# A change to a kernel

A Trainium2 kernel in raw Bass. Each change is traced through the code before it is run; then its result is given, and at the end why.

## The inputs

From the reference program:

~~~python
D_MODEL = 1024
BATCH = 1
SEQ = 1024
DEPTH = 1
PLE_DIM = 256
D_POOL = D_MODEL // 2
POOL_WINDOWS = (2, 4, 8, 16)
N_POOL_GROUPS = len(POOL_WINDOWS)
POOL_GROUP_DIM = D_POOL // N_POOL_GROUPS
SB_HEADS = 8
SB_HEAD_DIM = 64
D_SB = SB_HEADS * SB_HEAD_DIM
Q_BLOCK = 128
D_FF = ((8 * D_MODEL // 3 + 255) // 256) * 256
D_IN = D_POOL + 3 * D_SB + 2 * D_MODEL
RMS_EPS = 1e-6
A_HEADS = 8
A_HEAD_DIM = 64
A_WIDTH = A_HEADS * A_HEAD_DIM
DECAY_LORA = 64
ICLR_LORA = 64
DECAY_SCALE = 0.6065306597
GN_EPS = 64e-5
B_HEADS = 8
QK_NOPE_DIM = 64
QK_ROPE_DIM = 32
V_HEAD_DIM = 64
Q_LORA_RANK = 256
KV_LORA_RANK = 128
B_WIDTH = B_HEADS * V_HEAD_DIM
ROPE_THETA = 10000.0
NORM_EPS = 1e-6
N_BRANCHES = 2
SHIFT_COLS = 3 * A_WIDTH + DECAY_LORA + ICLR_LORA
IN_COLS = SHIFT_COLS + A_WIDTH + Q_LORA_RANK + KV_LORA_RANK + QK_ROPE_DIM + B_WIDTH + N_BRANCHES * D_MODEL
_drawn_inputs = setup_inputs
def setup_inputs(seed=0):
    out = dict(first_inputs(seed))
    for name, value in second_inputs(seed + 1).items():
        if name != "x":
            out[name + "_2"] = value
    return out
def setup_inputs(seed=0):
    import zlib
    import numpy as np
    out = dict(_drawn_inputs(seed))
    spreads = {}
    factors = {'pool_scale': 3.754,
     'norm_ple': 8.0,
     'b_gate_2': 8.0,
     'k_k_2': 48.2,
     'gn_bias_2': 57.728,
     'g_q_2': 8.0,
     'g_kv_2': 7.702,
     'w0_2': 3.371,
     'w_decay_up_2': 6.325,
     'w_iclr_up_2': 2.88,
     'k_a_2': 8.0,
     'gn_gain_2': 8.0}
    for name, (base, spread) in spreads.items():
        noise = np.random.default_rng([zlib.crc32(name.encode()), seed]).standard_normal(out[name].shape)
        drawn = base * np.exp(spread * noise) if base else spread * noise
        out[name] = __import__('jax').numpy.asarray(drawn.astype(out[name].dtype))
    for name, factor in factors.items():
        out[name] = (out[name] * factor).astype(out[name].dtype)
    return out
~~~

## The kernel

This version passes the check below. Parts that the changes do not touch are left out, as marked.

~~~python
from contextlib import ExitStack
import numpy as np
import concourse.bass as bass
from concourse import mybir
F32 = mybir.dt.float32
F32R = mybir.dt.float32r
BF16 = mybir.dt.bfloat16
I32 = mybir.dt.int32
ACT = mybir.ActivationFunctionType
ALU = mybir.AluOpType
AX = mybir.AxisListType
P = 128
D = 1024
S = 1024
HALF = 512
KT = D // P
# ... lines 17 to 20 left out
WINDOWS = (2, 4, 8, 16)
PAIRS = 4
HD = 64
FF = 2816
FF_TILES = FF // P
FF_CHUNKS = (7, 8, 7)
FF_PAIRS = FF_TILES // 2
QUARTER = KT // 2
# ... lines 29 to 42 left out
for _name, _width in (("ident", P), ("mean", P), ("headsum", P),
                      ("sb_mask", P), ("mla_mask", P), ("mean_eps", P), ("pair_ident", HD), ("strict_t", HD),
                      ("incl_t", HD), ("lev0", HD), ("lev0_t", HD), ("lev1", HD), ("lev2", HD), ("lev3", HD),
                      ("lev4", HD), ("lev5", HD), ("rope_sum", P), ("pool_count", 64), ("reset", HALF),
                      ("rope", 8)):
# ... lines 48 to 52 left out
for _name, _width in (("norm_mix", 8), ("norm_ffn", 8), ("norm_ple", 8), ("norm_final", 8), ("pool_scale", 4),
                      ("g_pre", 8), ("g_post", 8), ("b_gate", 16), ("mu", 13), ("w0", 4), ("a0", 4), ("k_k", 4),
                      ("k_a", 4), ("r_k", 4), ("gn_gain", 4), ("gn_bias", 4), ("g_q", 2), ("g_kv", 1)):
    VEC[_name] = _at
    _at += _width
N_VEC = _at
BLK = {"pool": 0}
TILE = {"pool": 0}
def _stage(name, after, blocks, tiles):
    BLK[name] = BLK[after] + blocks
# ... lines 63 to 67 left out
_stage("down", "ffn", 4 * FF_PAIRS, 2 * 5 * 2 * FF_PAIRS)
_stage("ple", "down", KT * len(FF_CHUNKS), KT * len(FF_CHUNKS))
_stage("mla", "ple", 10, 16)
_stage("rwkv", "mla", 4 + 2 * 4, 4 + 5 * 4)
_stage("merge2", "rwkv", 2 + 4 * 8, 2 + 10 * 4)
_stage("out2", "merge2", 8, 16)
_stage("end", "out2", 8, 0)
# ... lines 75 to 81 stand in the diff
    def __init__(self, nc, ctx):
        self.nc, self.ctx, self.sems = nc, ctx, {}
        self.ahead, self.half, self.row = {}, {}, {}
    def sem(self, name):
        name = SHARED[name][0] if name in SHARED else name
        if name not in self.sems:
            self.sems[name] = self.ctx.enter_context(self.nc.semaphore(name))
        return self.sems[name]
    def at(self, name, offset, shape, dt=F32):
        return self.nc.alloc_sbuf_tensor_at(name, [P, *shape], dt, offset=offset)
def shared_wait(k, engine, name, n):
    engine.wait_ge(k.sem(name), n + SHARED[name][1])
def layout(nc, ctx):
    k = Core(nc, ctx)
    kb = 1024
    W = 16512
    K = W + 24 * kb
    H = K + 10 * kb
    X = H + 64 * kb
    C = X + 32 * kb
    V = C + 64 * kb
    k.w_raw = k.at("w_raw", W, [2, SUB, P])
# ... lines 104 to 135 left out
    k.sb_e = k.at("sb_e", X + 12 * kb, [S])
    k.sb_f = k.at("sb_f", X + 16 * kb, [FAILS, S])
    k.sb_vt = k.at("sb_vt", V + 4 * kb, [S])
# ... lines 139 to 155 stand in the diff
    k.p_raw = k.at("p_raw", C + 16 * kb, [2, S])
    k.p_hi = k.at("p_hi", C, [2, S], F32R)
    k.p_lo = k.at("p_lo", C + 8 * kb, [2, S], F32R)
# ... lines 159 to 193 left out
    at = X + 3 * 4128
# ... lines 195 to 214 left out
    at = C + 12 * kb
# ... lines 216 to 236 left out
    at = V + 2 * kb
# ... lines 238 to 241 left out
    k.dps = nc.alloc_psum_tensor("dps", [P, 2, S], F32)
# ... lines 243 to 251 left out
def dense(k, pe, blk, slot, sub, rhs_hi, rhs_lo, n_k, pair, use, done, rows=P, ready=None,
          first=True, last=True, split=2, freed=None, halves=(0, 1)):
    pe.wait_ge(k.sem("w_split"), blk + split)
    if first:
        pe.wait_ge(k.sem(f"pair{pair}_out"), use + 1)
# ... lines 257 to 266 left out
    if done is not None:
        mm.then_inc(k.sem(done), 1)
    return mm
def dense_part(k, pe, blk, slot, pair, use, done, lo, hi, freed=None):
    if lo == 0:
        pe.wait_ge(k.sem("w_split"), blk + 2)
        pe.wait_ge(k.sem(f"pair{pair}_out"), use + 1)
# ... lines 274 to 280 left out
    if hi == 6 * KT:
        mm.then_inc(k.sem(done), 1)
# ... lines 283 to 285 left out
    pe.wait_ge(k.sem("sumsq_done"), KT * (norm + 1) + 2)
# ... lines 287 to 289 left out
    mm.then_inc(k.sem("stat_done"), 1)
# ... lines 291 to 300 left out
def split_dve(k, dve, fill, n, gain=None, src=None):
# ... lines 302 to 308 left out
    ins.then_inc(k.sem("h_lo_done"), 1)
def square_wait(k, act, norm, n):
    act.wait_ge(k.sem("sumsq_done"), n + (KT * norm + 1))
def square_act(k, act, norm, n, sq, waited=False):
    if not waited:
        square_wait(k, act, norm, n)
    if not isinstance(n, int) and not waited:
        fixed_wait(k, act)
    k.nc.scalar.activation(sq, one(k.x, n), ACT.Square).then_inc(k.sem("sq_done"), 1)
def sumsq_begin(k, dve, norm):
    if norm:
        dve.wait_ge(k.sem("stat_done"), norm)
    k.nc.vector.memset(norm_sums(k, norm)[0][:, :], 0.0).then_inc(k.sem("sumsq_zero"), 1)
    dve.wait_ge(k.sem("sumsq_zero"), norm + 1)
def sumsq_dve(k, dve, norm, n, sq):
    dve.wait_ge(k.sem("sumsq_done"), n + (KT * norm + 2))
    dve.wait_ge(k.sem("sq_done"), n + (KT * norm + 1))
    sums = norm_sums(k, norm)[0][:, :]
    k.nc.vector.tensor_tensor(sums, sums, sq, ALU.add).then_inc(k.sem("sumsq_done"), 1)
def inv_act(k, act, norm):
    act.wait_ge(k.sem("stat_done"), norm + 1)
    k.nc.scalar.activation(norm_sums(k, norm)[1][:, :], k.aps[:, 0:2, :].rearrange("p a b -> p (a b)"), ACT.Sqrt,
                           bias=EPS).then_inc(k.sem("std_done"), 1)
def inv_dve(k, dve, norm):
    dve.wait_ge(k.sem("std_done"), norm + 1)
    k.nc.vector.reciprocal(k.inv[:, :], norm_sums(k, norm)[1][:, :]).then_inc(k.sem("inv_done"), 1)
    dve.wait_ge(k.sem("inv_done"), norm + 1)
# ... lines 336 to 338 left out
def entry_act(k, act, x_t):
    for q, (lo, hi) in enumerate(X_PARTS):
        act.dma_start(k.x[:, lo:hi, :], x_t[:, lo:hi, :]).then_inc(k.sem(f"x_loaded{q}"), 16)
# ... lines 342 to 350 left out
def raw_act(k, act, g):
    act.wait_ge(k.sem("blk_done"), BLK["pool"] + g + 1)
    act.wait_ge(k.sem("u_zero"), 1)
    k.nc.scalar.activation(k.u_pad[g][:, 16:], k.dps[:, g % 2, :], ACT.Copy).then_inc(k.sem(f"pair{g % 2}_out"), 1)
# ... lines 355 to 378 left out
def pool_group_dve(k, dve, g):
    v = k.nc.vector
    w, u_pad, sums = WINDOWS[g], k.u_pad[g], sum(range(g + 1)) + g + 1
    dve.wait_ge(k.sem("const_loaded"), 16)
    dve.wait_ge(k.sem(f"pair{g % 2}_out"), g // 2 + 2)
    v.tensor_tensor(u_pad[:, 16:], u_pad[:, 16:], k.inv[:, :], ALU.mult).then_inc(k.sem("win_done"), 1)
    dve.wait_ge(k.sem("win_done"), sums)
    src, reach, step = u_pad, 1, 1
    while step < w:
        dst = k.win[0] if src is not k.win[0] else k.win[1]
# ... lines 389 to 391 left out
        dve.wait_ge(k.sem("win_done"), sums)
        src, step = dst, 2 * step
# ... lines 394 to 405 left out
def pool_act(k, act):
# ... lines 407 to 412 left out
    for own, across in (HEADS, HEADS[::-1]):
        k.nc.scalar.activation(k.sb_mask_x[across, :], k.const[own, slice(*CONST["sb_mask"])], ACT.Copy).then_inc(k.sem("masks_done"), 1)
# ... lines 415 to 426 left out
SMALL = HALF // P
# ... lines 428 to 435 left out
def turned_after(s):
    upto = lambda s: s - (3 if s < N_UNITS and UNITS[s][1] < SMALL else 2) if s >= 0 else -1
    done = max([upto(r) for r in range(s)], default=-1)
# ... lines 439 to 461 left out
def sb_result_pe(k, pe, i):
# ... lines 463 to 465 left out
    mm.then_inc(k.sem("sb_ot_done"), 1)
def sb_pair_pe(k, pe, i, before):
    mul, ident = k.nc.tensor.matmul, const(k, "ident")
    blk, use = i * 4 + BLK["sb"], i * 2 + TILE["sb"] // 2
    part = (rows(k.h_hi), rows(k.h_lo), KT)
# ... lines 471 to 489 left out
    def scores(u):
# ... lines 491 to 498 left out
        near = w // 2 if b >= SMALL else w
# ... lines 500 to 514 left out
        u, first, n = TURNS[g]
# ... lines 516 to 522 left out
        u, first, n = TURNS[g]
# ... lines 524 to 539 left out
    far = dense(k, pe, blk + n_k, slot_k, 2, behind(k.h_hi, 2), behind(k.h_lo, 2), KT - 2, 0, use + 1, None, first=False, halves=(1,))
    far.then_inc(k.sem("blk_done"), KT // 2 - n_k)
# ... lines 542 to 560 left out
def sb_pair_dve(k, dve, i, before):
# ... lines 562 to 564 left out
    def branch():
        dve.wait_ge(k.sem("sb_ya_hi_done"), i + 1)
# ... lines 567 to 570 left out
    dve.wait_ge(k.sem("blk_done"), blk + n_v)
# ... lines 572 to 579 left out
    dve.wait_ge(k.sem("blk_done"), blk + n_q)
# ... lines 581 to 598 left out
            dve.wait_ge(k.sem("blk_done"), blk + 4)
# ... lines 600 to 606 left out
def sb_result_act(k, act, i):
    act.wait_ge(k.sem("sb_ot_done"), i + 1)
    fixed_wait(k, act)
    k.nc.scalar.activation(one(k.yb_hi, i), k.aps[:, 0:2, :].rearrange("p a b -> p (a b)"), ACT.Copy).then_inc(k.sem("sb_yb_hi_done"), 1)
def sb_pair_act(k, act, i, before):
    a = k.nc.scalar
    def copy(g):
        u, first, n = TURNS[g]
# ... lines 615 to 621 left out
    def branch():
# ... lines 623 to 625 left out
            act.wait_ge(k.sem("blk_done"), i * 4 + (BLK["sb"] + 1))
            fixed_wait(k, act)
        a.activation(one(k.ya_hi, i), k.dps[:, 1, :], ACT.Copy, scale=vec(k, "pool_scale", i)).then_inc(k.sem("sb_ya_hi_done"), 1)
# ... lines 629 to 671 left out
def merge_dve(k, dve, blk0, use0):
    v = k.nc.vector
    def gates(i, j):
        blk = i * 6 + (blk0 + 3 * j)
        for g in range(2):
            dve.wait_ge(k.sem("blk_done"), blk + (g + 1))
            v.tensor_tensor(k.tmp[g][:, :], k.dps[:, g, :], k.inv[:, :], ALU.mult).then_inc(k.sem(f"pair{g}_out"), 1)
    def branches(i, j, between=lambda: None):
# ... lines 680 to 684 left out
        dve.wait_ge(k.sem("blk_done"), blk + 3)
# ... lines 686 to 703 left out
def merge_act(k, act, use0, bias):
    with act.Fori(0, KT // 2) as i:
        for j in range(2):
            for g in range(2):
                act.wait_ge(k.sem(f"pair{g}_out"), i * 4 + (use0[g] + 2 * j + 2))
# ... lines 709 to 713 left out
    act.wait_ge(k.sem("blk_done"), blk_end)
# ... lines 715 to 717 left out
def out_pe(k, pe):
    def tile(i, j, freed=None):
        dense(k, pe, i * 2 + (BLK["out"] + j), j, 0, rows(k.h_hi), rows(k.h_lo), KT, j, i + TILE["out"] // 2, "blk_done",
              ready=("h_lo_done", KT) if j == 0 else None, freed=freed)
    with pe.Fori(0, KT // 2 - 1) as i:
        for j in range(2):
            tile(i, j)
    tile(KT // 2 - 1, 0)
    tile(KT // 2 - 1, 1, "out_h_free")
# ... lines 727 to 750 stand in the diff
def out_added(k, engine, n):
    engine.wait_ge(k.sem(f"pair{n % 2}_out"), n // 2 + TILE["out"] // 2 + 2)
def x_half(k, n, late):
    return k.x[:, n, late * HALF:(late + 1) * HALF]
def op_dve(k, dve, *steps):
    v = k.nc.vector
    for step in steps:
        name, q = step[:-1], int(step[-1])
        near, far = vec(k, "norm_ffn", q), vec(k, "norm_ffn", q + QUARTER)
        if name.endswith("lo"):
            op = name[:-2]
            hi, lo = op_tile(k, op, q)
            op_act_wait(k, dve, f"{op}hi{q}")
            if op[0] == "b":
                x, gain = (x_half(k, q, 0), near) if op == "b11" else (x_half(k, q + QUARTER, int(op == "b22")), far)
                ins = v.scalar_tensor_tensor(lo, x, gain, hi.bitcast(F32), ALU.mult, ALU.subtract)
            else:
                if op == "t2" or op == "t1" and q < QUARTER - 1:
                    op_dve_wait(k, dve, f"{'n4' if op == 't2' else 't2'}{q}")
                ins = v.tensor_tensor(lo, op_whole(k, op, q), hi.bitcast(F32), ALU.subtract)
        elif name == "d":
            out_added(k, dve, q if q < QUARTER - 1 else 5)
            ins = v.tensor_tensor(op_whole(k, "t1", q), x_half(k, q, 1), x_half(k, q, 0), ALU.subtract)
        else:
            out = op_whole(k, name, q)
            op_free(k, dve, q)
            out_added(k, dve, q + QUARTER)
            if name == "t2":
                op_act_wait(k, dve, f"t1{q}")
                less = op_whole(k, "t1", q)
            elif name == "n4":
                op_act_wait(k, dve, f"f{q}")
                op_dve_wait(k, dve, f"t2{q}")
                shared_wait(k, dve, "x_spilled0", 16)
                less = op_whole(k, "t2", q)
            else:
                op_act_wait(k, dve, f"f{q}")
                less = out
            ins = v.scalar_tensor_tensor(out, x_half(k, q + QUARTER, int(name != "n4")), far, less, ALU.mult, ALU.subtract)
        ins.then_inc(k.sem("op_lo"), 1)
def op_act(k, act, *steps):
    a = k.nc.scalar
    for step in steps:
        name, q = step[:-1], int(step[-1])
        near, far = vec(k, "norm_ffn", q), vec(k, "norm_ffn", q + QUARTER)
        if name.endswith("hi"):
            op = name[:-2]
            hi, lo = op_tile(k, op, q)
            if op == "b11":
                out_added(k, act, q)
                ins = a.activation(hi, x_half(k, q, 0), ACT.Copy, scale=near)
            elif op[0] == "b":
                op_free(k, act, q)
                out_added(k, act, q + QUARTER)
                ins = a.activation(hi, x_half(k, q + QUARTER, int(op == "b22")), ACT.Copy, scale=far)
            else:
                if op == "t1":
                    op_act_wait(k, act, f"t1{q}")
                else:
                    op_dve_wait(k, act, f"{op}{q}")
                ins = a.activation(hi, op_whole(k, op, q), ACT.Copy)
        elif name == "t1":
            op_dve_wait(k, act, f"d{q}")
            ins = a.activation(op_whole(k, "t1", q), op_whole(k, "t1", q), ACT.Copy, scale=near)
        else:
            op_free(k, act, q)
            ins = a.activation(op_whole(k, "t3", q), x_half(k, q, 1), ACT.Copy, scale=near)
        ins.then_inc(k.sem("op_hi"), 1)
# ... lines 819 to 828 stand in the diff
        add(n)
        if n < 3:
            op_dve(k, dve, f"d{n}")
        squared(n)
# ... lines 833 to 849 stand in the diff
    for n in range(KT - 1):
        square(n)
        if n < 3:
            op_act(k, act, f"b11hi{n}", f"t1{n}", f"t1hi{n}")
# ... lines 854 to 881 stand in the diff
    return p * (2 * each) + (each * g + n)
def ff_product_wait(k, engine, p, g, j):
    if j < 6:
        shared_wait(k, engine, "ff_product", ff_at(p, g, 6, j + 1))
    else:
        engine.wait_ge(k.sem("blk_done"), ff_at(p, g, 2, BLK["ffn"] + 2))
def ff_raw_wait(k, engine, p, g, s):
    engine.wait_ge(k.sem(f"w_loaded{s}"), ff_at(p, g, 16, BLK["ffn"] // 2 * 16 + 16))
def ff_raw(k, f, far):
    return k.w_raw[:, f, far * QUARTER:(far + 1) * QUARTER, :]
def ff_product_pe(k, pe, p, g, j, opening=False):
    if j == 0:
        pe.wait_ge(k.sem("pair0_out"), FF_USE if opening else ff_at(p, g, 5, FF_USE - 5))
    elif j == 1 and opening:
        pe.wait_ge(k.sem("pair1_out"), FF_USE)
    elif j in (3, 5):
        pe.wait_ge(k.sem("pair0_out"), ff_at(p, g, 5, FF_USE + (1 if j == 3 else 2)))
    if j < 6:
        shared_wait(k, pe, "ff_lo", ff_at(p, g, 6, j + 1))
# ... lines 901 to 904 left out
    for q in range(QUARTER):
        if opening:
            op_dve_wait(k, pe, f"{OP_ORDER[j]}lo{q}")
# ... lines 908 to 914 left out
        mm.then_inc(k.sem("blk_done"), 2)
# ... lines 916 to 918 left out
def ff_sums(k, dve, v, p, g):
    if not (isinstance(p, int) and p + g == 0):
        shared_wait(k, dve, "ff_lo", ff_at(p, g, 6, 0))
    else:
        out_added(k, dve, 4)
    for s in range(2):
        ff_raw_wait(k, dve, p, g, s)
    s1, s2, s4, s3 = (t[:, :, :] for t in k.ff_s)
    for n, (out, a, b, op) in enumerate(((s1, ff_raw(k, 1, 0), ff_raw(k, 1, 1), ALU.add), (s2, s1, ff_raw(k, 0, 0), ALU.subtract),
                                         (s4, ff_raw(k, 0, 1), s2, ALU.subtract), (s3, ff_raw(k, 0, 0), ff_raw(k, 1, 0), ALU.subtract))):
        if n in (1, 2):
            shared_wait(k, dve, "ff_sum", ff_at(p, g, 4, n))
        v.tensor_tensor(out, a, b, op).then_inc(k.sem("ff_sum"), 1)
def ff_hi_act(k, act, p, g, j):
    if not (isinstance(p, int) and p + g == 0):
        if j < 6:
            shared_wait(k, act, "ff_product", ff_at(p, g, 6, j - 5))
        else:
            act.wait_ge(k.sem("blk_done"), ff_at(p, g, 2, BLK["ffn"]))
    elif j in (1, 2):
# ... lines 939 to 946 stand in the diff
    else:
        ff_raw_wait(k, act, p, g, int(j == 6))
# ... lines 949 to 956 stand in the diff
        hi, lo = k.ff_w[j]
        for n in range(2):
            at = slice(n * QUARTER // 2, (n + 1) * QUARTER // 2)
            done = k.nc.gpsimd.tensor_tensor(lo[:, at, :], src[:, at, :], hi[:, at, :].bitcast(F32), ALU.subtract)
        if j < 6:
            done.then_inc(k.sem("ff_lo"), 1)
# ... lines 963 to 969 stand in the diff
        yield c, n, before, BLK["down"] + KT * c, TILE["down"] + KT * c
        before += n
def ffn_pe(k, pe):
# ... lines 973 to 979 stand in the diff
            for j in range(7):
                ff_product_pe(k, pe, p, g, j)
    for c, n_f, before, blk, tile in down_places():
# ... lines 983 to 985 left out
                dense(k, pe, i * 2 + (blk + j), j, 0, hid_hi, hid_lo, n_f, j, i + tile // 2, "blk_done",
                      ready=("hid_lo_done", before) if j == 0 else None)
def ff_scale_dve(k, dve, p, g):
    out = (k.ff_gate, k.ff_up)[g]
    dve.wait_ge(k.sem("pair0_out"), ff_at(p, g, 5, FF_USE + 5))
    for f in range(2):
        k.nc.vector.tensor_tensor(out[:, f, :], out[:, f, :], k.inv[:, :], ALU.mult).then_inc(k.sem("hid_done" if g else "pair1_out"), 1)
def ff_matrix_dve(k, dve, p, g, between, scale=True):
    v = k.nc.vector
# ... lines 995 to 1002 stand in the diff
    v.tensor_tensor(out[:, 0, HALF:], sums, part, ALU.add).then_inc(done, 1)
    between(1)
    ff_product_wait(k, dve, p, g, 4)
    dve.wait_ge(done, ff_at(p, g, 5, FF_USE + 2))
    v.tensor_tensor(out[:, 0, HALF:], far, out[:, 0, HALF:], ALU.add).then_inc(done, 1)
    between(2)
    ff_product_wait(k, dve, p, g, 5)
    v.tensor_tensor(out[:, 1, HALF:], sums, part, ALU.add).then_inc(done, 1)
# ... lines 1011 to 1016 stand in the diff
        for f in range(2):
            dve.wait_ge(k.sem("silu_done"), p * 2 + (f + 1))
            dve.wait_ge(k.sem("hid_done"), p * 4 + (f + 1))
            v.tensor_tensor(out[:, f, :], out[:, f, :], k.ff_gate[:, f, :], ALU.mult).then_inc(k.sem("hid_done"), 1)
        dve.wait_ge(k.sem("hid_done"), p * 4 + 4)
def hid_lo_dve(k, dve, c, t):
    f = sum(FF_CHUNKS[:c]) + t
    dve.wait_ge(k.sem("hid_hi_done"), f + 1)
    hi, lo = k.hid[c][:, hid_at(c, t), 0, :], k.hid[c][:, hid_at(c, t), 1, :]
    k.nc.vector.tensor_tensor(lo, k.hid_raw[c][:, hid_at(c, t), 1, :], hi.bitcast(F32), ALU.subtract).then_inc(k.sem("hid_lo_done"), 1)
def ffn_dve(k, dve):
# ... lines 1028 to 1060 stand in the diff
    with dve.Fori(1, FF_PAIRS - 1) as p:
        ff_matrix_dve(k, dve, p, 0, sums(p, 1))
        ff_matrix_dve(k, dve, p, 1, sums(p + 1, 0))
    ff_matrix_dve(k, dve, FF_PAIRS - 1, 0, sums(FF_PAIRS - 1, 1))
    ff_matrix_dve(k, dve, FF_PAIRS - 1, 1, closing)
    dve.sem_inc(k.sem("pair1_out"), 5 * 2 * FF_PAIRS - 2 * FF_PAIRS)
    hid_lo_dve(k, dve, 0, 6)
    dve.sem_inc(k.sem("h_hi_done"), KT)
    dve.sem_inc(k.sem("h_lo_done"), KT)
    for c, n_f, before, blk, tile in down_places():
        def add(i, j):
            n = i * 2 + j
            dve.wait_ge(k.sem("blk_done"), i * 2 + (blk + j + 1))
            v.tensor_tensor(one(k.x, n), k.dps[:, j, :], one(k.x, n), ALU.add).then_inc(k.sem(f"pair{j}_out"), 1)
        if c < len(FF_CHUNKS) - 1:
            for n in range(KT):
                if c == 0 and n % 2 == 0:
                    shared_wait(k, dve, f"x_back{n // 2}", 16)
                add(n // 2, n % 2)
                if n < FF_CHUNKS[c + 1]:
                    hid_lo_dve(k, dve, c + 1, n)
            continue
        sumsq_begin(k, dve, 2)
        with dve.Fori(0, KT // 2) as i:
            for j in range(2):
                add(i, j)
# ... lines 1087 to 1095 stand in the diff
        act.wait_ge(k.sem("pair1_out"), p * 2 + (FF_USE + f + 1))
        k.nc.scalar.activation(k.ff_gate[:, f, :], k.ff_gate[:, f, :], ACT.Silu).then_inc(k.sem("silu_done"), 1)
# ... lines 1098 to 1119 stand in the diff
        ff_silu_act(k, act, p)
def hid_store(k, act, p, hid_t):
    act.wait_ge(k.sem("hid_done"), p * 4 + 4)
    out = hid_t[:, p * 2:p * 2 + 2, :] if isinstance(p, int) else hid_t[:, bass.ds(p * 2, 2), :]
    act.dma_start(out, k.ff_up[:, :, :]).then_inc(k.sem("hid_stored"), 16)
def hid_load(k, act, c, t, hid_t):
    f = sum(FF_CHUNKS[:c]) + t
    shared_wait(k, act, "hid_stored", 16 * (f // 2 + 1))
    act.dma_start(k.hid_raw[c][:, hid_at(c, t), 1, :], hid_t[:, f, :]).then_inc(k.sem(f"hid_loaded{f % 4}"), 16)
def hid_hi_act(k, act, c, t):
    f = sum(FF_CHUNKS[:c]) + t
    shared_wait(k, act, f"hid_loaded{f % 4}", 16 * (f // 4 + 1))
    k.nc.scalar.activation(k.hid[c][:, hid_at(c, t), 0, :], k.hid_raw[c][:, hid_at(c, t), 1, :], ACT.Copy).then_inc(k.sem("hid_hi_done"), 1)
def hid_chunk_act(k, act, c, hid_t):
    n = FF_CHUNKS[c]
# ... lines 1135 to 1142 stand in the diff
    for j in range(6):
        ff_hi_act(k, act, 0, 1, j)
    ff_up_act(k, act, 0)
    with act.Fori(1, last) as p:
        ff_gate_act(k, act, p, hid_t)
        ff_up_act(k, act, p)
    ff_gate_act(k, act, last, hid_t)
# ... lines 1150 to 1162 stand in the diff
    act.wait_ge(k.sem("blk_done"), BLK["down"])
    for q in range(2):
        act.dma_start(k.x[:, 2 * q:2 * q + 2, :], x1_t[:, 2 * q:2 * q + 2, :]).then_inc(k.sem(f"x_back{q}"), 16)
    hid_store(k, act, last, hid_t)
    shared_wait(k, act, "hid_stored", 16 * FF_PAIRS)
    for q in range(2, 4):
        act.dma_start(k.x[:, 2 * q:2 * q + 2, :], x1_t[:, 2 * q:2 * q + 2, :]).then_inc(k.sem(f"x_back{q}"), 16)
    for c in range(1, len(FF_CHUNKS)):
        if c > 1:
            act.wait_ge(k.sem("blk_done"), BLK["down"] + KT * (c - 1))
        for t in range(4):
            hid_load(k, act, c, t, hid_t)
        hid_chunk_act(k, act, c, hid_t)
    tile = TILE["down"] + KT * (len(FF_CHUNKS) - 1)
    with act.Fori(0, KT // 2) as i:
        for j in range(2):
            act.wait_ge(k.sem(f"pair{j}_out"), i + (tile // 2 + 2))
# ... lines 1180 to 1186 left out
PLE = {tile: (t % 2, TILE["ple"] // 2 + t // 2) for t, tile in enumerate(PLE_ORDER)}
def ple_wait(k, engine, tile):
    pair, use = PLE[tile]
    engine.wait_ge(k.sem(f"pair{pair}_out"), use + 2)
def ple_pe(k, pe):
    b = BLK["ple"]
    later = lambda x: lambda t: x[:, t + 6, :]
    for kind, n in PLE_ORDER:
        pair, use = PLE[kind, n]
# ... lines 1196 to 1207 left out
def ple_dve(k, dve):
# ... lines 1209 to 1216 left out
    def gate(n, between=lambda: None):
        pair = PLE["gate", n][0]
# ... lines 1219 to 1223 left out
        else:
            dve.wait_ge(k.sem("blk_done"), b + GATE_AT[n] + 1)
            v.tensor_tensor(k.tmp[n % 2][:, :], k.dps[:, pair, :], k.inv[:, :], ALU.mult).then_inc(k.sem(f"pair{pair}_out"), 1)
# ... lines 1227 to 1233 left out
    def sums(n):
# ... lines 1235 to 1241 left out
    between = iter(range(KT - 1))
# ... lines 1243 to 1249 left out
def ple_act(k, act, p_t, x1_t, pos_t):
    a = k.nc.scalar
    b = BLK["ple"]
    act.wait_ge(k.sem("blk_done"), b)
# ... lines 1254 to 1258 left out
    act.wait_ge(k.sem("blk_done"), b + 1)
    a.activation(k.tmp0[:, :], k.dps[:, PLE["gate", 0][0], :], ACT.Copy).then_inc(k.sem(f"pair{PLE['gate', 0][0]}_out"), 1)
    def keep(n):
# ... lines 1262 to 1264 left out
            act.wait_ge(k.sem("blk_done"), b + PROJ_AT[n // 4] + 1)
        if n >= 4:
            act.wait_ge(k.sem("ple_x_done"), n - 3)
        pair = PLE["proj", n][0]
        a.activation(k.p_proj[:, n % 4, :], k.dps[:, pair, :], ACT.Copy).then_inc(k.sem(f"pair{pair}_out"), 1)
# ... lines 1270 to 1297 left out
    act.wait_ge(k.sem("blk_done"), BLK["mla"])
# ... lines 1299 to 1302 left out
    pe.wait_ge(k.sem("sumsq_done"), KT * 4 + 2)
# ... lines 1304 to 1310 left out
    mm.then_inc(k.sem("stat_done"), 1)
def next_inv_act(k, act, std_t):
    both = lambda n: k.aps[:, n:n + 2, :].rearrange("p a b -> p (a b)")
    act.wait_ge(k.sem("stat_done"), 4)
    k.nc.scalar.activation(k.std[:, :], both(0), ACT.Sqrt, bias=EPS * EPS).then_inc(k.sem("std_done"), 1)
# ... lines 1316 to 1328 left out
    pe.wait_ge(k.sem("std_done"), 4)
# ... lines 1330 to 1348 left out
def latent_dve(k, dve):
# ... lines 1350 to 1371 left out
    def take(n, pair, use):
        dve.wait_ge(k.sem("blk_done"), BLK["mla"] + n + 2)
        v.tensor_tensor(k.latent[:, (n + 2) % 3, :], k.dps[:, pair, :], k.inv[:, :], ALU.mult).then_inc(k.sem(f"pair{pair}_out"), 1)
# ... lines 1375 to 1398 left out
def latent_act(k, act, std_t):
    a = k.nc.scalar
    act.wait_ge(k.sem("x1_spilled"), 64)
    act.wait_ge(k.sem("blk_done"), BLK["mla"] + 1)
# ... lines 1403 to 1406 left out
    def latent(n, pair, use, hi, gain, at):
        act.wait_ge(k.sem(f"pair{pair}_out"), use + 2)
# ... lines 1409 to 1440 left out
    dve.wait_ge(k.sem("blk_done"), mla_block(i))
# ... lines 1442 to 1444 left out
def mla_product_pe(k, pe, i, sub, n_k, part, x_hi, x_lo, done):
# ... lines 1446 to 1451 left out
    mm.then_inc(k.sem(done), 1)
# ... lines 1453 to 1458 left out
def mla_pair_pe(k, pe, i, end):
    mul, ident = k.nc.tensor.matmul, const(k, "ident")
    for h in range(2):
# ... lines 1462 to 1490 left out
        def ahead(step):
# ... lines 1492 to 1539 left out
        dve.wait_ge(k.sem("blk_done"), mla_block(i) + 1)
# ... lines 1541 to 1601 left out
        self.sem, self.names = sem, names
# ... lines 1603 to 1636 left out
    for name, pair, blocks in order:
# ... lines 1638 to 1643 left out
class Half:
# ... lines 1645 to 1647 left out
    def at(self, steps, name):
        n = len(steps.names)
        return self.i * (2 * n) + (self.g * n + steps.names.index(name) + 1)
    def wait(self, engine, steps, name):
        engine.wait_ge(self.k.sem(steps.sem), self.at(steps, name))
def wait_out(k, engine, name):
    engine.wait_ge(k.sem(f"pair{RW[name][2]}_out"), RW[name][3] + 2)
def wait_free(k, pe, name):
    pe.wait_ge(k.sem(f"pair{RW[name][2]}_out"), RW[name][3] + 1)
def wait_tile(k, engine, name):
    engine.wait_ge(k.sem("blk_done"), RW[name][0] + 1)
# ... lines 1659 to 1685 left out
        first, last = Half(k, i, 0), Half(k, i, 1)
# ... lines 1687 to 1712 left out
        self.ahead, self.masks, self.level, self.u0, self.n, self.m, self.s = ahead, masks, level, u0, n, m, s
# ... lines 1714 to 1718 left out
def rw_half_pe(k, pe, u, before, tiles, inserted, count, opening=None):
# ... lines 1720 to 1725 left out
        for at in range(filled, min(filled + n, total)):
# ... lines 1727 to 1732 left out
    def free(name):
        u.wait(pe, *TAKEN_BY[ROTATING[ROTATING.index(name) - BANKS]])
    def mul(out, at, c, lhs, rhs, start=True, stop=True):
# ... lines 1736 to 1883 left out
    src, wait = {"mean": (flat(k.half["y"]), (Y_COPIES, "y")), "var": (k.rw_out[:, u.g, :], (Y_COPIES, "sq"))}[name]
# ... lines 1885 to 1895 left out
    dve.wait_ge(k.sem("blk_done"), BLK["rwkv"] + 2)
# ... lines 1897 to 1902 left out
    for step in SETUP.names:
        rw_setup_dve(k, dve, half, step)
    rw_take_dve(k, dve, "v", 0)
    for step in AHEAD.names:
# ... lines 1907 to 1910 left out
    for step in Y_VALUES.names + ["gated"]:
# ... lines 1912 to 1919 left out
def rw_take_dve(k, dve, name, i):
    tile = f"{name}{i}"
    wait_tile(k, dve, tile)
    k.nc.vector.tensor_tensor(rw_seq(k, name), k.dps[:, RW[tile][2], :], k.inv[:, :], ALU.mult).then_inc(k.sem(f"pair{RW[tile][2]}_out"), 1)
# ... lines 1924 to 1929 left out
def rw_pair_dve(k, dve, i):
    v = k.nc.vector
    first, last = Half(k, i, 0), Half(k, i, 1)
    before, after = (Half(k, i - 1, 1) if i else None), (Half(k, i + 1, 0) if i < PAIRS - 1 else None)
# ... lines 1934 to 1937 left out
    def ahead(u, *steps):
# ... lines 1939 to 1945 left out
    def z_take():
        tile = f"z{i}"
        wait_tile(k, dve, tile)
        v.tensor_tensor(k.rw_z[:, :], k.dps[:, RW[tile][2], :], k.inv[:, :], ALU.mult).then_inc(k.sem(f"pair{RW[tile][2]}_out"), 1)
# ... lines 1950 to 1968 left out
def rw_setup_dve(k, dve, u, step):
    v = k.nc.vector
    ts, i = u.tokens, u.i
    done = k.sem("rw_setup")
    if step == "l":
        wait_out(k, dve, f"w{i}")
        v.tensor_tensor_scan(k.rw_l[:, ts], const(k, "reset"), k.rw_sg[:, ts], 0.0, ALU.mult, ALU.add).then_inc(done, 1)
# ... lines 1976 to 2004 left out
    elif name in ("bq", "kq"):
# ... lines 2006 to 2016 left out
        for step in slots.get(slot, ()):
# ... lines 2018 to 2025 left out
    for first, which, out, part in (("lt_x", "lev0_t", "xt", "xt_part"), ("l", "lev0", "xm", "x_part")):
# ... lines 2027 to 2031 left out
    for name, out, which in (("ak_t", "akt", "strict_t"), ("rb_t", "arbt", "incl_t")):
# ... lines 2033 to 2062 left out
def rw_result_dve(k, dve, u, step):
# ... lines 2064 to 2069 left out
    elif step.startswith("rstd"):
        part = slice(int(step[-1]) * P, (int(step[-1]) + 1) * P)
# ... lines 2072 to 2159 left out
def rw_pair_act(k, act, i, w_up, branches, gates):
    a = k.nc.scalar
    m = k.half
    first, last = Half(k, i, 0), Half(k, i, 1)
    before, after = (Half(k, i - 1, 1) if i else None), (Half(k, i + 1, 0) if i < PAIRS - 1 else None)
# ... lines 2165 to 2169 left out
    def opening(u, prior):
# ... lines 2171 to 2237 left out
def rw_result_act(k, act, u, step):
    a = k.nc.scalar
    done = k.sem("rw_y_copy")
# ... lines 2241 to 2269 left out
        act.wait_ge(k.sem("blk_done"), BLK["merge2"])
# ... lines 2271 to 2284 left out
    at = lambda x, n: lambda t: x[:, n, :]
# ... lines 2286 to 2320 left out
        dve.wait_ge(k.sem("blk_done"), BLK["out2"])
    dve.wait_ge(k.sem("h_hi_done"), 5 * KT + n + 1)
    k.nc.vector.tensor_tensor(k.h_lo[:, n, :], k.merged[:, n, :], k.h_hi[:, n, :].bitcast(F32), ALU.subtract).then_inc(k.sem("h_lo_done"), 1)
# ... lines 2324 to 2331 left out
        dve.wait_ge(k.sem("blk_done"), n + (BLK["merge2"] + 1))
# ... lines 2333 to 2376 left out
def out2_pe(k, pe):
    def part(r, f, parts, done):
# ... lines 2379 to 2397 left out
        pe.wait_ge(k.sem("h_lo_done"), 5 * KT + n + 1)
# ... lines 2399 to 2420 left out
def out2_act(k, act, row_gain, std_rows):
# ... lines 2422 to 2436 left out
    sums, mean, std = k.row["sum"], k.row["mean"], k.row["std"]
# ... lines 2438 to 2442 left out
                act.wait_ge(k.sem("sq_done"), 4 * KT + at)
            a.activation(k.row_sq[:, :], row_sums(k, r)[:, row_half(f)], ACT.Square, accum_out=sums[:, at:at + 1]).then_inc(k.sem("sq_done"), 1)
            act.wait_ge(k.sem("sq_done"), 4 * KT + at + 1)
            if f == 0:
                a.activation(mean[:, r:r + 1], sums[:, at:at + 1], ACT.Copy, scale=1.0 / D, bias=EPS).then_inc(k.sem("stat_done"), 1)
        act.wait_ge(k.sem("stat_done"), r + 5)
        a.activation(std[:, r:r + 1], sums[:, at:at + 1], ACT.Sqrt, scale=1.0 / D, bias=mean[:, r:r + 1]).then_inc(k.sem("std_done"), 1)
# ... lines 2450 to 2524 left out
PIECES = 4
def stream_pool(k, pool, n_blk):
# ... lines 2527 to 2540 left out
    def split(i, s, first, pieces, highs, free=None):
# ... lines 2542 to 2548 left out
        for n in range(pieces):
            done = low(s, n, pieces, i * (2 * pieces) + (highs + s * pieces + n + 1))
        done.then_inc(k.sem("w_split"), 1)
    pool.wait_ge(k.sem("w_loaded0"), 16)
    for half in range(2):
        for n in (2 * half, 2 * half + 1):
            high(0, n, PIECES)
        for n in (2 * half, 2 * half + 1):
            done = low(0, n, PIECES, n + 1)
# ... lines 2558 to 2747 left out
def kernel(**inputs):
# ... lines 2749 to 2759 left out
    with ExitStack() as ctx:
        t["x1_t"] = nc.dram_tensor("x1_t", (P, KT, S), F32, kind="Internal").ap()
        t["std_t"] = nc.dram_tensor("std_t", (P, S), F32, kind="Internal").ap()
        t["hid_t"] = nc.dram_tensor("hid_t", (P, FF_TILES, S), F32, kind="Internal").ap()
# ... lines 2764 to 2768 left out
~~~

## The check

Each version is built for the chip and then run in the instruction-level simulator with its race detector on. The run must end, and the outputs must be finite and agree with the reference within bounds. A version can fail by a data race, a semaphore race, a deadlock, NaN or inf, wrong values, a read of memory that it has not written, or a refusal by the build. The simulator fills memory that was never written with NaN and refuses most reads of bytes that still belong to an earlier tile.

## Change 1, to the kernel above

~~~diff
--- before.py
+++ after.py
@@ -75,7 +75,7 @@
 SHARED = {"ff_product": ("branch_a_done", KT), "ff_hi": ("sb_yb_hi_done", PAIRS), "ff_lo": ("sb_vtr_done", PAIRS),
           "ff_sum": ("sb_e_done", PAIRS), "op_hi": ("sb_v_done", PAIRS), "op_lo": ("sb_k_done", PAIRS),
           "hid_stored": ("sb_near_done", PAIRS), "x_spilled0": ("x_loaded0", 16), "x_spilled1": ("x_loaded1", 16),
-          "x_back0": ("x_loaded2", 16), "x_back1": ("x_loaded3", 16), "x_back2": ("sb_ot_done", PAIRS), "x_back3": ("sb_ya_hi_done", PAIRS),
+          "x_again_rest": ("x_loaded2", 16), "x_back0": ("x_loaded2", 32), "x_back1": ("x_loaded3", 16), "x_back2": ("sb_ot_done", PAIRS), "x_back3": ("sb_ya_hi_done", PAIRS),
           "hid_loaded0": ("pooled_done", POOL_GROUPS), "hid_loaded1": ("head_done", POOL_GROUPS),
           "ff_taken": ("pool_lo_done", POOL_GROUPS), "hid_loaded2": ("body_done", POOL_GROUPS), "hid_loaded3": ("pool_hi_done", POOL_GROUPS)}
 class Core:
@@ -139,17 +139,19 @@
     k.sb_o = k.at("sb_o", V + 4 * kb, [KT, P])
     k.sb_at = k.at("sb_at", V + 8 * kb, [2, HALF])
     k.merged = k.at("merged", X, [KT, S])
-    k.x_again = k.at("x_again", C, [KT, S])
     k.hid, k.hid_raw = ([k.at(f"hid{kind}{c}", at, [n, 2, S], dt) for c, (n, at) in enumerate(zip(FF_CHUNKS, (C + 8 * kb, H, C)))]
                         for kind, dt in (("", F32R), ("_raw", F32)))
     k.op, k.op_raw = ([k.at(f"op{kind}{n}", at, [QUARTER, width, HALF], dt)
                        for n, (at, width) in enumerate(((C + 32 * kb, 4), (H, 4), (H + 32 * kb, 4), (X, 2)))]
                       for kind, dt in (("", F32R), ("_raw", F32)))
-    k.op_t1 = k.at("op_t1", C + 20 * kb, [HALF])
+    k.op_first, k.op_first_raw = ([k.at(f"op_first{kind}{n}", C + (16 + 8 * n) * kb, [4, HALF], dt) for n in range(2)]
+                                  for kind, dt in (("", F32R), ("_raw", F32)))
+    k.op_t1 = k.at("op_t1", C + 12 * kb, [HALF])
     k.ff_w = [[k.at(f"ff_w{j}{n}", at + n * step * kb, [QUARTER, P], F32R) for n in range(2)]
-              for j, (at, step) in enumerate(((C, 2), (W + 8 * kb, 8), (W + 10 * kb, 8), (C + 4 * kb, 2), (C + 8 * kb, 2),
+              for j, (at, step) in enumerate(((C, 2), (W + 8 * kb, 8), (W + 10 * kb, 8), (H, 2), (H + 4 * kb, 2),
                                               (W + 12 * kb, 8), (W + 14 * kb, 8)))]
-    k.ff_s = [k.at(f"ff_s{n}", C + (12 + 2 * n) * kb, [QUARTER, P]) for n in range(4)]
+    k.ff_near = [k.at(f"ff_near{g}", H + (32 + 2 * g) * kb, [HALF]) for g in range(2)]
+    k.ff_s = [k.at(f"ff_s{n}", C + (4 + 2 * n) * kb, [QUARTER, P]) for n in range(4)]
     k.ff_part = [k.at(f"ff_part{g}", V + (4 + 2 * g) * kb, [HALF]) for g in range(2)]
     k.ff_gate = k.at("ff_gate", X + 16 * kb, [2, S])
     k.ff_up = k.at("ff_up", X + 24 * kb, [2, S])
@@ -727,24 +729,32 @@
 OP_ORDER = ("b11", "b21", "t1", "t2", "b22", "t3", "n4")
 OP_PLACE = {"b11": (0, 0), "t1": (0, 2), "b21": (1, 0), "t2": (1, 2), "b22": (2, 0), "t3": (2, 2), "n4": (3, 0)}
 OP_DVE = ["d0", "b11lo0", "d1", "b11lo1", "d2", "b11lo2", "b11lo3", "d3", "t1lo3"]
-OP_DVE += [f"{_name}{_q}" for _q in range(3) for _name in ("t2", "b21lo", "t1lo")]
-OP_DVE += ["t23", "b21lo3"] + [f"{_name}{_q}" for _q in range(4) for _name in ("n4", "t2lo")]
-OP_DVE += [f"{_name}{_q}" for _name in ("b22lo", "t3", "t3lo", "n4lo") for _q in range(4)]
-OP_ACT = [f"{_name}{_q}" for _q in range(3) for _name in ("b11hi", "t1", "t1hi")] + ["b11hi3", "t13", "t1hi3"]
-OP_ACT += [f"{_name}{_q}" for _q in range(4) for _name in ("b21hi", "f", "b22hi", "t2hi")]
-OP_ACT += [f"{_name}{_q}" for _name in ("n4hi", "t3hi") for _q in range(4)]
+OP_PARTS = {"first": [f"{_name}0" for _name in ("t2", "b21lo", "t1lo", "b22lo", "t3", "n4", "t2lo", "t3lo", "n4lo")],
+            "ahead": ["t21", "b21lo1", "t1lo1", "n41", "t2lo1", "t22", "b21lo2", "t1lo2"],
+            "third": ["t23", "b21lo3"], "fourth": ["n42", "t2lo2", "n43", "t2lo3"], "fifth": ["b22lo1", "b22lo2", "b22lo3"],
+            "sixth": ["t31", "t32", "t33", "t3lo1", "t3lo2", "t3lo3"], "seventh": ["n4lo1", "n4lo2", "n4lo3"]}
+OP_DVE = OP_DVE[:-2] + OP_PARTS["first"] + OP_DVE[-2:] + [_step for _part in list(OP_PARTS)[1:] for _step in OP_PARTS[_part]]
+OP_ACT = [f"{_name}{_q}" for _q in range(3) for _name in ("b11hi", "t1", "t1hi")] + ["b11hi3"]
+OP_ACT += ["b21hi0", "f0", "b22hi0", "t2hi0", "t3hi0", "n4hi0", "t13", "t1hi3"]
+OP_ACT += [f"{_name}{_q}" for _q in range(1, 4) for _name in ("b21hi", "f", "b22hi", "t2hi")]
+OP_ACT += [f"{_name}{_q}" for _name in ("n4hi", "t3hi") for _q in range(1, 4)]
 def op_tile(k, name, q):
     n, at = OP_PLACE[name]
-    return k.op[n][:, q, at, :], k.op[n][:, q, at + 1, :]
+    t = k.op_first[n - 1] if q == 0 and n in (1, 2) else k.op[n][:, q]
+    return t[:, at, :], t[:, at + 1, :]
 def op_whole(k, name, q):
     n, at = OP_PLACE[name]
-    return k.op_t1[:, :] if (name, q) == ("t1", QUARTER - 1) else k.op_raw[n][:, q, at + 1, :]
+    if (name, q) == ("t1", QUARTER - 1):
+        return k.op_t1[:, :]
+    return k.op_first_raw[n - 1][:, at + 1, :] if q == 0 and n in (1, 2) else k.op_raw[n][:, q, at + 1, :]
 def op_dve_wait(k, engine, step):
     shared_wait(k, engine, "op_lo", OP_DVE.index(step) + 1)
 def op_act_wait(k, engine, step):
     shared_wait(k, engine, "op_hi", OP_ACT.index(step) + 1)
 def op_free(k, engine, q):
-    if q < QUARTER - 1:
+    if q == 0:
+        out_added(k, engine, 0)
+    elif q < QUARTER - 1:
         engine.wait_ge(k.sem("out_h_free"), 2 * q + 2)
     else:
         engine.wait_ge(k.sem("blk_done"), BLK["ffn"])
@@ -819,10 +829,13 @@
 def out_dve(k, dve):
     v = k.nc.vector
     sumsq_begin(k, dve, 1)
-    dve.wait_ge(k.sem("x_again_loaded"), 16)
     def add(n):
+        if n == 0:
+            dve.wait_ge(k.sem("x_again_loaded"), 16)
+        elif n == QUARTER:
+            shared_wait(k, dve, "x_again_rest", 16)
         dve.wait_ge(k.sem("blk_done"), BLK["out"] + n + 1)
-        v.tensor_tensor(k.x[:, n, :], k.dps[:, n % 2, :], k.x_again[:, n, :], ALU.add).then_inc(k.sem(f"pair{n % 2}_out"), 1)
+        v.tensor_tensor(k.x[:, n, :], k.dps[:, n % 2, :], k.x[:, n, :], ALU.add).then_inc(k.sem(f"pair{n % 2}_out"), 1)
     def squared(n):
         sumsq_dve(k, dve, 1, n, k.sq[n % 2][:, :])
     for n in range(QUARTER):
@@ -833,17 +846,20 @@
         op_dve(k, dve, f"b11lo{n}")
     for n in range(QUARTER, KT - 1):
         add(n)
-        if n == 5:
-            op_dve(k, dve, "d3")
         squared(n)
-    op_dve(k, dve, "t1lo3")
-    op_dve(k, dve, *OP_DVE[OP_DVE.index("t20"):OP_DVE.index("t23")])
+        if n == QUARTER:
+            op_dve(k, dve, *OP_PARTS["first"])
+        elif n == 5:
+            op_dve(k, dve, "d3", "t1lo3")
+    op_dve(k, dve, *OP_PARTS["ahead"])
     add(KT - 1)
-    op_dve(k, dve, *OP_DVE[OP_DVE.index("t23"):OP_DVE.index("n42")])
+    op_dve(k, dve, *OP_PARTS["third"])
 def out_act(k, act, x_t, x1_t):
     merged_split_act(k, act, BLK["out"] - 1, 0)
-    act.wait_ge(k.sem("blk_done"), BLK["out"])
-    act.dma_start(k.x_again[:, :, :], x_t).then_inc(k.sem("x_again_loaded"), 16)
+    act.wait_ge(k.sem("h_lo_done"), KT + QUARTER)
+    act.dma_start(k.x[:, 0:QUARTER, :], x_t[:, 0:QUARTER, :]).then_inc(k.sem("x_again_loaded"), 16)
+    act.wait_ge(k.sem("h_lo_done"), 2 * KT)
+    act.dma_start(k.x[:, QUARTER:KT, :], x_t[:, QUARTER:KT, :]).then_inc(k.sem("x_again_rest"), 16)
     def square(n):
         out_added(k, act, n)
         square_act(k, act, 1, n, k.sq[n % 2][:, :])
@@ -854,28 +870,28 @@
         elif n == 3:
             op_act(k, act, "b11hi3")
             act.dma_start(x1_t[:, 0:QUARTER, :], k.x[:, 0:QUARTER, :]).then_inc(k.sem("x_spilled0"), 16)
+        elif n == QUARTER:
+            op_act(k, act, "b21hi0", "f0", "b22hi0", "t2hi0", "t3hi0", "n4hi0")
         elif n == 5:
             op_act(k, act, "t13", "t1hi3")
-    for j in range(3):
+    for j in range(2):
         ff_hi_act(k, act, 0, 0, j)
-    for q in range(3):
+    for q in range(1, 3):
         op_act(k, act, *(f"{name}{q}" for name in ("b21hi", "f", "b22hi", "t2hi")))
     out_added(k, act, KT - 1)
     act.dma_start(x1_t[:, QUARTER:KT, :], k.x[:, QUARTER:KT, :]).then_inc(k.sem("x_spilled1"), 16)
     op_act(k, act, "b21hi3", "f3", "b22hi3", "t2hi3")
-    op_act(k, act, *(f"n4hi{q}" for q in range(2)))
-    for j in range(3, 5):
+    square(KT - 1)
+    for j in range(2, 4):
         ff_hi_act(k, act, 0, 0, j)
-    shared_wait(k, act, "x_spilled1", 16)
-    op_dve_wait(k, act, "b21lo3")
+    op_act(k, act, "n4hi1")
     ff_take_act(k, act, 0, 0, "near")
-    op_act(k, act, *(f"n4hi{q}" for q in range(2, 4)))
-    for j in range(5, 7):
-        ff_hi_act(k, act, 0, 0, j)
+    op_act(k, act, "n4hi2", "n4hi3")
     act.wait_ge(k.sem("sumsq_done"), 2 * KT + 1)
     ff_take_act(k, act, 0, 0, "part")
-    square(KT - 1)
-    op_act(k, act, *(f"t3hi{q}" for q in range(QUARTER)))
+    for j in range(4, 7):
+        ff_hi_act(k, act, 0, 0, j)
+    op_act(k, act, "t3hi1", "t3hi2", "t3hi3")
 FF_USE = TILE["ffn"] // 2 + 1
 FF_SUMS = {2: 0, 3: 1, 4: 2, 5: 3}
 def ff_at(p, g, each, n):
@@ -939,8 +955,8 @@
         act.wait_ge(k.sem("blk_done"), BLK["ffn"] - 1)
     elif j in (5, 6):
         act.wait_ge(k.sem("blk_done"), BLK["ffn"])
-    else:
-        out_added(k, act, 4)
+    elif j:
+        act.wait_ge(k.sem("out_h_free"), 2)
     if j in FF_SUMS:
         shared_wait(k, act, "ff_sum", ff_at(p, g, 4, FF_SUMS[j] + 1))
         src = k.ff_s[FF_SUMS[j]][:, :, :]
@@ -949,8 +965,8 @@
         src = ff_raw(k, int(j == 6), int(j != 0))
     k.nc.scalar.activation(k.ff_w[j][0][:, :, :], src, ACT.Copy).then_inc(k.sem("ff_hi"), 1)
 def ff_lo_pool(k, pool, p, g):
-    if isinstance(p, int) and p + g == 0:
-        ff_sums(k, pool, k.nc.gpsimd, 0, 0)
+    if isinstance(p, int):
+        ff_sums(k, pool, k.nc.gpsimd, 0, g)
     for j in range(7):
         shared_wait(k, pool, "ff_hi", ff_at(p, g, 7, j + 1))
         src = k.ff_s[FF_SUMS[j]][:, :, :] if j in FF_SUMS else ff_raw(k, int(j == 6), int(j != 0))
@@ -963,7 +979,7 @@
         else:
             done.then_inc(k.sem("w_split"), 2)
 def hid_at(c, t):
-    return (t + 1) % FF_CHUNKS[0] if c == 0 else t
+    return (0, 3, 4, 5, 6, 1, 2)[t] if c == 0 else t
 def down_places():
     before = 0
     for c, n in enumerate(FF_CHUNKS):
@@ -973,7 +989,7 @@
     for g in range(2):
         for j in range(7):
             ff_product_pe(k, pe, 0, g, j, opening=g == 0)
-            if g == 1 and j == 1:
+            if g == 0 and j == 6:
                 stat(k, pe, 1)
     with pe.Fori(1, FF_PAIRS) as p:
         for g in range(2):
@@ -995,8 +1011,12 @@
     out = (k.ff_gate, k.ff_up)[g]
     sums, far, part = ff_bank(k, g, 0), ff_bank(k, g, 4), k.ff_part[g][:, :]
     done = k.sem("pair0_out")
+    if g and not (isinstance(p, int) and p == 0):
+        shared_wait(k, dve, "hid_stored", p * 16)
+    elif not g and not (isinstance(p, int) and p == 0):
+        dve.wait_ge(k.sem("hid_done"), p * 4)
     shared_wait(k, dve, "ff_taken", ff_at(p, g, 3, 1))
-    v.tensor_tensor(out[:, 0, 0:HALF], sums, out[:, 0, 0:HALF], ALU.add).then_inc(done, 1)
+    v.tensor_tensor(out[:, 0, 0:HALF], sums, k.ff_near[g][:, :], ALU.add).then_inc(done, 1)
     between(0)
     shared_wait(k, dve, "ff_taken", ff_at(p, g, 3, 2))
     ff_product_wait(k, dve, p, g, 3)
@@ -1011,6 +1031,7 @@
     between(3)
     shared_wait(k, dve, "ff_taken", ff_at(p, g, 3, 3))
     v.tensor_tensor(out[:, 1, 0:HALF], sums, out[:, 1, 0:HALF], ALU.add).then_inc(done, 1)
+    between(4)
     if scale:
         ff_scale_dve(k, dve, p, g)
     if g:
@@ -1028,33 +1049,32 @@
     v = k.nc.vector
     def opening(n):
         if n == 0:
-            op_dve(k, dve, "n42", "t2lo2", "n43", "t2lo3", *(f"b22lo{q}" for q in range(QUARTER)), "t30")
-            op_dve_wait(k, dve, "t30")
+            op_dve(k, dve, *OP_PARTS["fifth"])
         elif n == 1:
-            op_dve(k, dve, "t31", "t32", "t33", *(f"t3lo{q}" for q in range(QUARTER)))
+            op_dve(k, dve, *OP_PARTS["sixth"])
             op_dve_wait(k, dve, "t31")
         elif n == 2:
-            op_dve(k, dve, *(f"n4lo{q}" for q in range(QUARTER)))
-            ff_sums(k, dve, k.nc.vector, 0, 1)
-        elif n == 3:
+            op_dve(k, dve, *OP_PARTS["seventh"])
+        else:
             sumsq_dve(k, dve, 1, KT - 1, k.sq[1][:, :])
     def root(n):
-        if n == 0:
-            ff_sums(k, dve, k.nc.vector, 1, 0)
-        elif n in (2, 3):
-            t = slice((n - 2) * HALF, (n - 1) * HALF)
+        if n < 2:
+            t = slice(n * HALF, (n + 1) * HALF)
             dve.wait_ge(k.sem("std_done"), 2)
             turned = v.reciprocal(k.inv[:, t], k.inv[:, t])
-            if n == 3:
+            if n:
                 turned.then_inc(k.sem("inv_done"), 1)
-                dve.wait_ge(k.sem("inv_done"), 2)
-                ff_scale_dve(k, dve, 0, 0)
+        elif n == 2:
+            ff_sums(k, dve, k.nc.vector, 1, 0)
+        else:
+            dve.wait_ge(k.sem("inv_done"), 2)
+            ff_scale_dve(k, dve, 0, 0)
     def sums(p, g):
         return lambda n: ff_sums(k, dve, k.nc.vector, p, g) if n == 0 else None
     def closing(n):
-        if 0 < n < 4:
-            for t in (2 * n - 2, 2 * n - 1):
-                hid_lo_dve(k, dve, 0, t)
+        for t in {1: (0,), 2: (1, 2), 3: (3, 4), 4: (5,)}.get(n, ()):
+            hid_lo_dve(k, dve, 0, t)
+    op_dve(k, dve, *OP_PARTS["fourth"])
     shared_wait(k, dve, "x_spilled1", 16)
     ff_matrix_dve(k, dve, 0, 0, opening, False)
     ff_matrix_dve(k, dve, 0, 1, root)
@@ -1087,9 +1107,9 @@
                 split_dve(k, dve, 3, i * 2 + j, "norm_ple")
                 sumsq_dve(k, dve, 2, i * 2 + j, k.sq[j][:, :])
 def ff_take_act(k, act, p, g, what):
-    j, f = {"near": (1, 0), "part": (2, 0), "far": (6, 1)}[what]
+    j = {"near": 1, "part": 2, "far": 6}[what]
     ff_product_wait(k, act, p, g, j)
-    dst = k.ff_part[g][:, :] if what == "part" else (k.ff_gate, k.ff_up)[g][:, f, 0:HALF]
+    dst = (k.ff_gate, k.ff_up)[g][:, 1, 0:HALF] if what == "far" else {"near": k.ff_near, "part": k.ff_part}[what][g][:, :]
     k.nc.scalar.activation(dst, ff_bank(k, g, j), ACT.Copy).then_inc(k.sem("ff_taken"), 1)
 def ff_silu_act(k, act, p):
     for f in range(2):
@@ -1098,22 +1118,21 @@
 def ff_gate_act(k, act, p, hid_t):
     ff_take_act(k, act, p - 1, 1, "far")
     ff_hi_act(k, act, p, 0, 6)
-    hid_store(k, act, p - 1, hid_t)
     for what in ("near", "part"):
         ff_take_act(k, act, p, 0, what)
+    hid_store(k, act, p - 1, hid_t)
     for j in range(6):
         ff_hi_act(k, act, p, 1, j)
 def ff_up_act(k, act, p):
     opening = isinstance(p, int) and p == 0
     ff_take_act(k, act, p, 0, "far")
     ff_hi_act(k, act, p, 1, 6)
-    if not opening:
+    if opening:
+        inv_act(k, act, 1)
+    else:
         ff_silu_act(k, act, p)
-        shared_wait(k, act, "hid_stored", p * 16)
     ff_take_act(k, act, p, 1, "near")
     ff_take_act(k, act, p, 1, "part")
-    if opening:
-        inv_act(k, act, 1)
     for j in range(6):
         ff_hi_act(k, act, p + 1, 0, j)
     if opening:
@@ -1135,8 +1154,8 @@
     for t in range(n):
         hid_hi_act(k, act, c, t)
         if t + 4 < n:
-            if (c, t) == (0, 2):
-                ff_product_wait(k, act, FF_PAIRS - 1, 1, 4)
+            if c == 0 and t:
+                ff_product_wait(k, act, FF_PAIRS - 1, 1, {1: 3, 2: 5}[t])
             hid_load(k, act, c, t + 4, hid_t)
 def ffn_act(k, act, hid_t, x1_t):
     last = FF_PAIRS - 1
@@ -1150,13 +1169,11 @@
     ff_take_act(k, act, last, 0, "far")
     ff_hi_act(k, act, last, 1, 6)
     shared_wait(k, act, "ff_lo", ff_at(last, 1, 6, 6))
-    for t in range(2):
-        hid_load(k, act, 0, t, hid_t)
+    hid_load(k, act, 0, 0, hid_t)
     ff_silu_act(k, act, last)
-    shared_wait(k, act, "hid_stored", last * 16)
     ff_take_act(k, act, last, 1, "near")
     ff_take_act(k, act, last, 1, "part")
-    for t in range(2, 4):
+    for t in range(1, 4):
         hid_load(k, act, 0, t, hid_t)
     hid_chunk_act(k, act, 0, hid_t)
     ff_take_act(k, act, last, 1, "far")
~~~

### Trace

1. The diff in order.
- SHARED: `x_again_rest` joins `x_loaded2` at base 16, and `x_back0` moves to base 32.
- layout: `x_again` goes. `op_first` is at C+16/C+24 KiB, `op_t1` at C+12, `ff_w` 3 and 4 at H..H+8, `ff_near` at H+32..H+36, `ff_s` at C+4..C+12.
- OP lists: new step order. `op_tile`, `op_whole` and `op_free` treat q=0 separately.
- `out_dve`: adds `k.x` in place and reorders op steps.
- `out_act`: two reloads of x, takes and squares moved.
- `ff_hi_act`: `out_h_free` wait for j=3,4.
- `ff_lo_pool`: Pool makes the sums for g=1.
- `hid_at`: new slot permutation. `ffn_pe`: `stat` moves to after g=0, j=6.
- `ff_matrix_dve`: waits on `hid_stored` and `hid_done`, near half read from `ff_near`, new `between(4)`.
- `ffn_dve`: `opening`, `root` and `closing` rewritten.
- Takes, `hid_store`, `inv_act`, hid loads and their waits moved.

2. Semaphore `x_loaded2`: entry gives 16, the rest reload 32, x_back0 48. `shared_wait(..., "x_again_rest", 16)` asks 32 and x_back0 asks 48. The first reload has its own semaphore, so the two reloads in flight never share one. This closes.

3. Does a reload overwrite `merged` while it is still being split? `merged` is at X, and the spill waits before n4 and ff_gate place `k.x` there too. The first DMA waits for `h_lo_done` KT+4 and the second for 2*KT. Each lo reads both merged and hi, so its completion covers the reads of that slice. Closed as far as the printed lines go; the merge split itself is left out.

4. Space at C: ff_w0 0..4 KiB, ff_s 4..12, op_t1 12..14, op_first 16..32, op0 32..64. At H, op1 q=0 is unused, so ff_w3/4 in 0..8 are free after `out_h_free` 2. op2 q=0 is unused, so ff_near in 32..36 is free once PE has finished the out stage, which product 1 implies. No overlap.

5. Step order. OP_DVE is d0, b11lo0, ..., b11lo3, first, d3, t1lo3, ahead, third, fourth, fifth, sixth, seventh. `out_dve` issues first at n=4 and d3, t1lo3 at n=5, then ahead and third. `ffn_dve` issues fourth, then `opening` the rest. OP_ACT matches too: six q=0 steps at n=4, t13/t1hi3 at n=5, then q=1..3, n4hi1..3, t3hi1..3. The first part does not lock: n40 needs f0, t20 and x_spilled0, whose DMA was issued at n=3.

6. Far take of (0,0) writes x[5]'s first half. Does the removed Activation wait on x_spilled1 leave it unordered? It waits for product 6, which needs n4lo3, issued by DVE after its own `x_spilled1` wait. Closed. For up at p>=1, far waits for product 6, PE's j=3 waited for DVE's first add, and that add follows `hid_stored` p*16. Closed.

7. hid chunk 0: t=1..4 map to slots 3..6 (C+32..64, op0, last read by product 2). t=5 is slot 1 (b21/t2) after product 3. t=6 is slot 2 (b22/t3) after product 5. The t=0 hi write covers ff_s 2,3 after `ff_lo` 6. `closing` at 2 needs only hi(2), issued before the product 5 wait. No cycle.

8. The callbacks of `ff_matrix_dve` are now `between(0)`, `between(1)`, `between(2)`, `between(3)` and the added `between(4)`. None is conditional, so the pass (0,0) calls `opening` with n = 0,1,2,3,4. The new body ends in `else: sumsq_dve(k, dve, 1, KT - 1, k.sq[1][:, :])`, where it used to read `elif n == 3`. Does n=4 do it again? Yes: neither 0, 1 nor 2 matches, so the else branch runs for both 3 and 4.

9. Values for that. Before n=3, `sumsq_done` is 2+8+7 = 17. The call at n=3 waits for 7+8+2 = 17 and `sq_done` 16, adds x[7]'s squares and makes 18. At n=4 both waits (17, 16) already hold, so `sums` is read and written a second time and the semaphore becomes 19. The squares of slice 7 are counted twice.

10. Is the second write ordered with the reader? `stat(k, pe, 1)` is now right after g=0, j=6 and waits for `sumsq_done` KT*2+2 = 18, met by the n=3 call. Its matmuls then read the norm-1 sums. DVE meanwhile waits only for `ff_taken` 3, Activation's far take, which needs product 6. PE issues product 6 before `stat`, so its completion says nothing about `stat` having read. DVE does the add to gate and then the second `tensor_tensor(sums, sums, sq)`. Nothing waits on `stat_done` between them. The accesses to `sums` by PE and DVE are unordered: a data race on every schedule as the detector sees it. The architecture page of the Trainium skill says engines run in parallel and synchronise only through semaphores.

11. `root` has the same shape: n<2, n==2, then `else`. In pass (0,1) it runs at n=3 and n=4, so `ff_scale_dve(k, dve, 0, 0)` runs twice. Gate is multiplied by inv twice, and `pair1_out` rises by 4 instead of 2. Activation's Silu waits for FF_USE+1 and FF_USE+2, met by the first scaling, and then reads and writes gate while the second scaling does the same: another race. `closing` uses a dict and `sums` tests n==0, so both tolerate n=4.

12. Remaining places. Pool's g=1 sums wait for `ff_lo` 6 and precede its own lo steps; the Pool call sites are left out. The near/part writes for p>=1 follow Silu's wait on `pair1_out` or the `hid_done` wait of `hid_store`. The bank map `ff_bank` is left out, so the new place of `stat` cannot be checked against products 4 and 6.

13. Ranking. Nothing found stops the run before the pass (0,0). The first fault met is the repeated square sum at `between(4)`, unordered with PE's read in `stat`, followed by the repeated gate scaling against Silu. Wrong values (slice 7 twice, gate scaled twice, shifted counts) would also result, but the race detector should report first. The forecast is a data race.

Verdict before the run: it fails with a data race (chance of passing: 4 in 100).

### Result

The version failed with a data race.

~~~text
RaceCondition: Single-core race (core 0)
READ(inv_58) without proper synchronization with prior op WRITE(inv_58) which is Activation instruction #305, but this READ is only synchronized with Activation instructions through #303.
Prior Instruction I-14640 : ACT Activation wait:S[stat_done]>=2 out=[dt.float32@inv_58_set:[[1024, 128], [1, 1024]]] in=[dt.float32@aps_set:[[2048, 128], [1, 1024]], 0.000001, 1, 0] func=ActivationFunctionType.Sqrt  update:S[std_done]++1
Current Instruction I-16640 : DVE TensorTensor wait:S[sq_done]>=16 out=[dt.float32@inv_58_set:[[1024, 128], [1, 1024]]] in=[dt.float32@inv_58_set:[[1024, 128], [1, 1024]], dt.float32@tmp1_60_set:[[1024, 128], [1, 1024]]] op=AluOpType.add  update:S[sumsq_done]++1
~~~

## Trying a fix

Steps 8 and 9 found it: the read of `inv_58` waiting for `sq_done` 16 is the repeated `sumsq_dve` at `between(4)`. The message pairs it with Activation's Sqrt (#305) in `inv_act`, not with the PE read of step 10. Step 11's `root` has the same slip, so both else branches need `n == 3`.

~~~diff
--- before.py
+++ after.py
@@ -1056,5 +1056,5 @@
         elif n == 2:
             op_dve(k, dve, *OP_PARTS["seventh"])
-        else:
+        elif n == 3:
             sumsq_dve(k, dve, 1, KT - 1, k.sq[1][:, :])
     def root(n):
@@ -1067,5 +1067,5 @@
         elif n == 2:
             ff_sums(k, dve, k.nc.vector, 1, 0)
-        else:
+        elif n == 3:
             dve.wait_ge(k.sem("inv_done"), 2)
             ff_scale_dve(k, dve, 0, 0)
~~~

Each helper now does its last step once: `sumsq_done` stops at 18 and `pair1_out` gains 2. Placing the scaling at 4 instead would lock, since the far take there follows Activation's Silu, which needs the scaling. `between(4)` stays for `closing`. What weighs against a pass is a second fault behind the first: the bank map for the moved `stat` and the hid reloads over C rest partly on left-out lines. Chance of passing: 77 in 100.

The patched version passed the check.

The passing run confirms that both guards together leave no fault the check can find, on the simulator and not on a chip. The patch cures the fault, adds no wait, and gives up nothing of the change: `between(4)` still serves `closing`. The `root` guard was not run alone, so the run does not prove its share. `sums` and `closing` already tolerate n = 4, and the printed lines show no other place to mend.

## Why change 1 failed

A callback's bare `else:` holds only for the arguments that its hook passes. Before the change `ff_matrix_dve` called no callback with 4, and `opening` and `root` tested for 3 by name.

The ordering rule comes from the Trainium skill's architecture page: engines synchronise only through semaphores. By the code a chip would be harmed too: the add can corrupt the root, and the gate is scaled twice on any schedule (not run).

The trace in hindsight. The forecast was right. Step 8 decided it, by running the callbacks for n = 4. Step 10 named PE's read in `stat` against DVE's write; the trace missed the reported pair, since it did not follow the sums tile on to Activation's Sqrt, which writes over it. Step 9's "The squares of slice 7 are counted twice" is false for the reported order: the Sqrt had already replaced the sums, so the second add lands on the root. Step 13 repeats it as "slice 7 twice". Step 11's second fault, the repeated scaling, is absent from the patched version, and no run showed it alone. Step 11's race of that scaling with Silu in the pass (0,1) is false, and step 13 repeats it: `between(4)` comes after the wait for the far take of (0,1), which Activation issues after that Silu, so the second scaling is ordered after it and multiplies its result. The two extra counts on `pair1_out` do harm later: they already meet the waits of the Silu at p = 1, which may then run before its own scaling. Steps 3 and 6 rest on the unprinted place of `k.x`, and step 12 leaves `ff_bank` open. The passing run found no fault in those places.

To carry over. When a change adds a call to a shared callback hook, run every callback with the new argument, and check each bare `else` that used to be an equality test; then check what other engine reuses the tile that the repeated instruction touches.
